# A change to a kernel

A Trainium2 kernel in raw Bass. Each change is traced through the code before it is run; then its result is given, and at the end why.

## The inputs

From the reference program:

~~~python
D_MODEL = 2048
BATCH = 1
SEQ = 256
DEPTH = 1
DEC_BATCH = 8
DEC_SEQ = 8
PAST_LEN = 256
PAGE_SIZE = 128
F32 = jnp.float32
N_META = 16
RMS_EPS = 1e-6
M_H = 4
M_DK = 128
M_DV = 256
M_CHUNK = 64
F_BIAS_INIT = 3.0
A_H = 8
A_DH = 128
IDX_H = 16
IDX_D = 64
TOPK_MAX = 256
Q_BLOCK = 128
REL_BUCKETS = 32
REL_MAX_DIST = 128
PEER_H = 8
PEER_DQ = 256
N_KEYS = 128
N_EXPERTS = N_KEYS * N_KEYS
PEER_TOPK = 16
PEER_BLOCK = 128
IN_SPLITS = (M_H * M_DK, M_H * M_DK, M_H * M_DV, M_H * M_DV, M_H, M_H,
             A_H * A_DH, A_H * A_DH, A_H * A_DH, IDX_H * IDX_D, IDX_D, IDX_H)
P_IN = sum(IN_SPLITS)
MIX = M_H * M_DV + A_H * A_DH
kernel_name = 'mlstm_dsa_peer_hybrid_step'
_drawn_inputs = setup_inputs
def setup_inputs(seed: int = 0) -> dict:
    key = jax.random.key(seed)
    ks = jax.random.split(key, 24)
    n_pages = PAST_LEN // PAGE_SIZE
    n_used = DEC_BATCH * n_pages
    n_pool = n_used + max(1, n_used // 4)
    def nrm(k, shape, s):
        return jax.random.normal(k, shape, F32) * s
    page_table = jax.random.permutation(ks[8], n_pool)[:n_used].reshape(DEC_BATCH, n_pages).astype(jnp.int32)
    return {
        'x_prompt': nrm(ks[0], (BATCH, SEQ, D_MODEL), 1.0),
        'x_sample': nrm(ks[1], (DEC_BATCH, DEC_SEQ, D_MODEL), 1.0),
        'cache_k': nrm(ks[2], (DEPTH, n_pool, PAGE_SIZE, A_H, A_DH), 1.0),
        'cache_v': nrm(ks[3], (DEPTH, n_pool, PAGE_SIZE, A_H, A_DH), 1.0),
        'cache_kidx': nrm(ks[4], (DEPTH, n_pool, PAGE_SIZE, IDX_D), 1.0),
        'state_C': nrm(ks[5], (DEPTH, DEC_BATCH, M_H, M_DK, M_DV), 0.1),
        'state_n': nrm(ks[6], (DEPTH, DEC_BATCH, M_H, M_DK), 0.1),
        'state_m': nrm(ks[7], (DEPTH, DEC_BATCH, M_H), 1.0),
        'page_table': page_table,
        'meta_tokens': nrm(ks[9], (N_META, D_MODEL), 1.0),
        'rel_bias': nrm(ks[10], (REL_BUCKETS, A_H), 0.5),
        'final_norm_g': 1.0 + nrm(ks[11], (D_MODEL,), 0.02),
        'norm1_g': 1.0 + nrm(ks[12], (DEPTH, D_MODEL), 0.02),
        'w_in': nrm(ks[13], (DEPTH, D_MODEL, P_IN), D_MODEL ** -0.5),
        'b_i': nrm(ks[14], (DEPTH, M_H), 0.1),
        'b_f': F_BIAS_INIT + nrm(ks[15], (DEPTH, M_H), 0.1),
        'mh_norm_g': 1.0 + nrm(ks[16], (DEPTH, M_H * M_DV), 0.02),
        'w_out': nrm(ks[17], (DEPTH, MIX, D_MODEL), MIX ** -0.5),
        'norm2_g': 1.0 + nrm(ks[18], (DEPTH, D_MODEL), 0.02),
        'peer_wq': nrm(ks[19], (DEPTH, D_MODEL, PEER_H * PEER_DQ), D_MODEL ** -0.5),
        'peer_k1': nrm(ks[20], (DEPTH, PEER_H, N_KEYS, PEER_DQ // 2), (PEER_DQ // 2) ** -0.5),
        'peer_k2': nrm(ks[21], (DEPTH, PEER_H, N_KEYS, PEER_DQ // 2), (PEER_DQ // 2) ** -0.5),
        'peer_u': nrm(ks[22], (DEPTH, N_EXPERTS, D_MODEL), D_MODEL ** -0.5),
        'peer_v': nrm(ks[23], (DEPTH, N_EXPERTS, D_MODEL), PEER_H ** -0.5),
    }
def setup_inputs(seed=0):
    import zlib
    import numpy as np
    out = dict(_drawn_inputs(seed))
    spreads = {}
    factors = {'final_norm_g': 8.423, 'b_f': 8.0, 'mh_norm_g': 3.107, 'norm2_g': 3.274}
    for name, (base, spread) in spreads.items():
        noise = np.random.default_rng([zlib.crc32(name.encode()), seed]).standard_normal(out[name].shape)
        drawn = base * np.exp(spread * noise) if base else spread * noise
        out[name] = __import__('jax').numpy.asarray(drawn.astype(out[name].dtype))
    for name, factor in factors.items():
        out[name] = (out[name] * factor).astype(out[name].dtype)
    return out
~~~

## The kernel

This version passes the check below. Parts that the changes do not touch are left out, as marked.

~~~python
from contextlib import ExitStack
import numpy as np
import concourse.bass as bass
from concourse import mybir
ALU = mybir.AluOpType
ACT = mybir.ActivationFunctionType
F32 = mybir.dt.float32
I32 = mybir.dt.int32
U32 = mybir.dt.uint32
FR = mybir.dt.float32r
AX_X = mybir.AxisListType.X
P = 128
D = 2048
KC = D // P
META, SEQ, SB, ST = 16, 256, 8, 8
TP = META + SEQ
TS = SB * ST
T = TP + TS
N = SEQ + TS
MH, DK, DV = 4, 128, 256
AH, DH = 8, 128
IH, ID = 16, 64
# ... lines 23 to 25 left out
KS = PAST + ST
QW = AH * ST // 2
# ... lines 28 to 30 left out
BUCKETS = 32
EPS = 1e-6
NEG = -1.0e30
GONE = -3.0e38
C_MQ, C_MK, C_MV, C_MO = 0, 512, 1024, 2048
C_IG, C_FG = 3072, 3076
C_AQ, C_AK, C_AV, C_IQ, C_IK, C_IW = 3080, 4104, 5128, 6152, 7176, 7240
J_MQ, J_MK, J_MV, J_MO, J_AQ, J_AK, J_AV, J_IQ = 0, 4, 8, 16, 24, 32, 40, 48
NJ = 56
# ... lines 40 to 43 left out
NAT = [(0, 128), (128, 128), (256, 16), (TP, TS)]
XTILES = [(0, 128), (128, 128), (256, 80)]
NTILES = [(0, 128), (128, 128), (256, 64)]
BTW = 400
# ... lines 48 to 53 stand in the diff
LD = 256
SMALL_LOADS = 11
SM_W = (128, 80)
SM = 208
def bucket_of(rel):
    rel = np.maximum(rel, 0)
    half = BUCKETS // 2
    nf = np.maximum(rel, 1).astype(np.float32)
    scale = np.float32(np.log(128 / half))
    large = half + (np.log(nf / np.float32(half)).astype(np.float32) / scale * np.float32(BUCKETS - half)).astype(np.int32)
    return np.where(rel < half, rel, np.minimum(large, BUCKETS - 1))
def constants():
    p = np.arange(P)
    out = {}
    out["ident"] = np.eye(P)
    out["ones"] = np.ones((P, P))
    out["iota"] = np.tile(np.arange(P), (P, 1))
# ... lines 71 to 80 stand in the diff
    out["spread_h"] = np.arange(IH)[:, None] == (p // ST)[None]
    out["same_t"] = (p % ST)[:, None] == np.tile(np.arange(ST), SB)[None]
    ht = np.arange(AH * ST)
# ... lines 84 to 88 left out
    at, packed, col = {}, [], 0
    for name, a in out.items():
        at[name] = (col, a.shape)
# ... lines 92 to 94 left out
def plan_jobs():
    jobs = []
    for i in range(3):
# ... lines 98 to 113 stand in the diff
        for h in range(AH + 3):
            jobs += [("aL", i, h)] if h < AH else []
            jobs += [("sI", h)] if h < SB and i else []
# ... lines 117 to 123 stand in the diff
            if 0 <= at_ < SB:
                jobs.append(((key, at_), lane % 6))
# ... lines 126 to 136 left out
    order, home, turn, used = {}, {}, {}, [0] * 8
    for n, (key, b) in enumerate(jobs):
# ... lines 139 to 141 left out
def build(nc, a, o, consts, const_at):
    JOB, HOME, TURN = plan_jobs()
    ctx = ExitStack()
    base = 16512
    def at(name, offset, shape, dt=F32):
        return nc.alloc_sbuf_tensor_at(name, shape, dt, offset=base + offset, align_bytes=4)
    def sem(name):
        return ctx.enter_context(nc.semaphore(name))
# ... lines 150 to 152 left out
    TOTAL = sum(ROUNDS)
# ... lines 154 to 160 left out
        part, k = n // KC, n % KC
# ... lines 162 to 166 left out
        def full_rows(w, part, rows_=range(KC)):
# ... lines 168 to 479 left out
    def tail_vector(dve, link):
# ... lines 481 to 622 left out
        def beside():
            point[0] += 1
            last = min(rounds_by(point[0]), TOTAL)
# ... lines 626 to 648 left out
    with ctx:
# ... lines 650 to 652 left out
        gcol = at("gcol", 1536, [P, 56])
        rms1 = at("rms1", 5888, [P, 6])
        small = 7232
        PR = 29696
        CH = T * 4
        projT = at("projT", PR, [P, NJ, T])
        xnat = at("xnat", PR, [P, 3, D])
        WR = PR + NJ * CH
        wring = [at(f"wring{s}", WR + s * 16384, [P, KC, LD]) for s in range(2)]
# ... lines 662 to 667 stand in the diff
        mk_nat = at("mk_nat", WR + 16448, [P, 4, MH * DK])
# ... lines 669 to 677 left out
        def const(name):
            c, shape = const_at[name]
            return c1[0:shape[0], c - NC0:c - NC0 + shape[1]]
        C0 = [at(f"C0_{s}", WR + s * 8224, [P, SB, DV + 1]) for s in range(2)]
        rows = 20992
        mrow = at("mrow", rows, [MH, T])
        rrow = at("rrow", rows + CH, [MH, T])
        crow = at("crow", rows + 2 * CH, [MH, T])
        wrow = at("wrow", rows + 3 * CH, [MH, T])
# ... lines 687 to 698 left out
        cc = WR + 31232
        ccol = at("ccol", cc, [P, 4, MH])
        ecol = at("ecol", cc + 64, [P, 3, MH])
        keep = [at(f"keep{i}", 1792 + 1088 * i, [P, TP]) for i in range(2)]
# ... lines 703 to 710 stand in the diff
        pages = at("pages", small + 40, [1, SB * 2], I32)
        nrow = at("nrow", small + 104, [SB * MH, P])
        relb = at("relb", small + 616, [BUCKETS, AH])
        npr = at("npr", small + 648, [P, MH])
# ... lines 715 to 735 stand in the diff
        bt = at("bt", 8192, [P, AH, BTW])
        logit = [at(f"logit{s}", PR + 1088 * s, [P, TP]) for s in range(3)]
# ... lines 738 to 767 left out
        TK = 124928
# ... lines 769 to 779 left out
        ssq = at("ssq", TK + 3040, [P, 4])
# ... lines 781 to 796 left out
        bank = [ctx.enter_context(nc.psum_tensor(f"bank{i}", [P, 512], F32)) for i in range(8)]
        accs = [bank[4:8], bank[0:4], bank[4:8]]
        rb_dram = nc.dram_tensor("rb_dram", (AH, RW), F32).ap()
        bank_free = [sem(f"bank_free{i}") for i in range(8)]
        mm_ready = sem("mm_ready")
        S = {n: sem(n) for n in (
            "const_in", "ki_sent", "v_sent", "m_sent", "nsa_done", "small_in", "x_in0", "x_in1", "x_in2", "g1_in", "mean_done", "rms_done",
# ... lines 804 to 810 stand in the diff
            "best_done", "gate_exp", "e_done", "wk_used", "wk_hi", "wk_lo", "lhs_hi", "lhs_lo", "xr_in", "g2_in", "keys_in", "norm_sq", "norm_ms", "norm_rms",
# ... lines 812 to 817 left out
        def take(eng, key):
            eng.wait_ge(mm_ready, JOB[key] + 1)
            return bank[HOME[key]]
        def give(ins, key):
            return ins.then_inc(bank_free[HOME[key]], 1)
        def evacuated(eng, key):
            eng.wait_ge(bank_free[HOME[key]], TURN[key] + 1)
        def banks_idle(eng, key, which=range(8)):
# ... lines 826 to 835 left out
        scale_k = float(DK) ** -0.5
# ... lines 837 to 841 left out
        def _(sp):
# ... lines 843 to 971 left out
        def _(pe):
            def open_bank(key):
                if TURN[key]:
                    pe.wait_ge(bank_free[HOME[key]], TURN[key])
                return bank[HOME[key]]
            def close(mm):
                mm.then_inc(mm_ready, 1)
            def flip(out_, in_, rows):
                return pe.transpose(out_, in_, ident[0:rows, 0:rows])
# ... lines 981 to 1036 left out
                pe.wait_ge(S[name], count)
            b = open_bank(("natki",))
# ... lines 1039 to 1109 stand in the diff
                t0 = META + P * i
                if i:
                    close(pe.matmul(open_bank(("wrep",))[:, 0:TS], const("spread_h"), iwT[:, TP:T], start=True, stop=True))
# ... lines 1113 to 1190 left out
        def _(act):
            steps = [0]
            def link(ins):
                steps[0] += 1
                ins.then_inc(S["act_step"], 1)
                act.wait_ge(S["act_step"], steps[0])
# ... lines 1197 to 1238 left out
            for n in range(TILES + 2):
# ... lines 1240 to 1246 left out
                if n == 4:
                    act.wait_ge(S["gates"], 1)
                    link(nc.scalar.activation(tmp[:], tmp[:], ACT.Exp, scale=-1.0))
                    nc.scalar.activation(tmp[:], tmp[:], ACT.Ln, bias=1.0).then_inc(S["gates_ln"], 1)
                elif n == 9:
                    act.wait_ge(S["rows_done"], 1)
                    nc.scalar.activation(erow[:], mrow[:], ACT.Exp, scale=-1.0)
                    nc.scalar.activation(wrow[:, TP:T], wrow[:, TP:T], ACT.Exp).then_inc(S["rows_exp"], 1)
                elif n == 38:
# ... lines 1256 to 1265 stand in the diff
                        act.wait_ge(S[f"natk_sent{q % 2}"], 16 * i)
# ... lines 1267 to 1283 stand in the diff
                        k = i * AH + h
                        act.wait_ge(S["logit_done"], k + 1)
                        nc.scalar.activation(logit[k % 3][:], logit[k % 3][:], ACT.Exp, bias=st[:, k % 2:k % 2 + 1], scale=-1.0,
                                             accum_out=st[:, 2 + k % 2:3 + k % 2]).then_inc(S["exp_done"], 1)
# ... lines 1288 to 1303 left out
            nc.scalar.copy(lh[:], mixA[:]).then_inc(S["lhs_hi"], 1)
            for q in range(SB + 1):
                if q < SB:
                    act.wait_ge(S["logitS_done"], q + 1)
                    nc.scalar.activation(logitS[q % 2][:], logitS[q % 2][:], ACT.Exp, bias=stS[:, q % 2:q % 2 + 1],
                                         accum_out=stS[:, 2 + q % 2:3 + q % 2]).then_inc(S["expS_done"], 1)
# ... lines 1310 to 1324 left out
        def _(pool):
            def fill_queries(q):
                cells_ = qpad[:, q % NQ, :].rearrange("p (h x) -> p h x", x=QW + ST)[:, :, 0:ST]
                nc.gpsimd.tensor_copy(cells_, projT[:, J_AQ:J_AQ + AH, TP + ST * q:TP + ST * q + ST]).then_inc(S["qpad_done"], 1)
            evacuated(pool, ("gcols",))
            pool.wait_ge(S["proj_mm"], TILES)
            nc.gpsimd.memset(mv_nat[:, :, :, DV:DV + 1], 1.0).then_inc(S["ones_set"], 1)
# ... lines 1332 to 1334 left out
            for n in range(2):
                rows_ = slice(ID * n, ID * n + ID)
                for c in range(IH // 2):
                    ins = nc.gpsimd.tensor_copy(iqz[rows_, :, (2 * c + n) * ST:(2 * c + n + 1) * ST],
                                                projT[rows_, J_IQ + c, TP:T].rearrange("p (b t) -> p b t", t=ST))
# ... lines 1340 to 1351 stand in the diff
                pool.wait_ge(S[f"c_sent{s}"], 32)
            for q in range(SB):
                if q >= 2:
                    take(pool, ("sL", q - 2))
                nc.gpsimd.tensor_copy(kT[q % 2][:, :, PAST:KS], projT[:, J_AK:J_AK + AH, TP + ST * q:TP + ST * q + ST]).then_inc(S["knew_done"], 1)
# ... lines 1357 to 1360 left out
        def _(dve):
            steps = [0]
            def link(ins):
                steps[0] += 1
                ins.then_inc(S["vec_step"], 1)
                dve.wait_ge(S["vec_step"], steps[0])
            def row_scale(i):
# ... lines 1368 to 1370 left out
                nc.vector.tensor_scalar(r, r, 1.0 / D, EPS, ALU.mult, ALU.add).then_inc(S["mean_done"], 1)
# ... lines 1372 to 1374 left out
                nc.vector.scalar_tensor_tensor(xnat[0:w, i, :], xnat[0:w, i, :], s, g1[0:w, :], ALU.mult, ALU.mult).then_inc(S["xn_done"], 1)
# ... lines 1376 to 1410 left out
            def index_sum(i, h):
# ... lines 1412 to 1415 left out
                else:
                    ins = nc.vector.scalar_tensor_tensor(keep[i][:], relu[k % 3][:], wcol[:, i, h:h + 1], keep[i][:], ALU.mult, ALU.add)
# ... lines 1418 to 1434 left out
            for n in range(TILES + 2):
# ... lines 1436 to 1444 left out
                        give(nc.vector.tensor_copy(brow[:, c * (RW // 2):(c + 1) * (RW // 2)], b[0:AH, 0:RW // 2]), ("bias", c))
# ... lines 1446 to 1454 left out
                elif n == 7:
                    gate_rows()
# ... lines 1457 to 1462 stand in the diff
                    evacuated(dve, ("wcol",))
                if IX_FIRST < n <= IX_FIRST + IH:
                    for k in (2 * (n - 1 - IX_FIRST), 2 * (n - 1 - IX_FIRST) + 1):
                        index_sum(*divmod(k, IH))
# ... lines 1467 to 1571 stand in the diff
            give(nc.vector.tensor_copy(nout[:], b[0:SB * MH, P:2 * P]), ("nout",))
            for i in range(2):
# ... lines 1574 to 1580 left out
                for h in range(AH + 1):
                    if h < AH:
# ... lines 1583 to 1588 left out
                        nc.vector.tensor_tensor_reduce(logit[k % 3][:], logit[k % 3][:], keep[i][:], -1.0, -GONE, ALU.add, ALU.min,
                                                       st[:, k % 2:k % 2 + 1]).then_inc(S["logit_done"], 1)
# ... lines 1591 to 1680 left out
~~~

## The check

Each version is built for the chip and then run in the instruction-level simulator with its race detector on. The run must end, and the outputs must be finite and agree with the reference within bounds. A version can fail by a data race, a semaphore race, a deadlock, NaN or inf, wrong values, a read of memory that it has not written, or a refusal by the build. The simulator fills memory that was never written with NaN and refuses most reads of bytes that still belong to an earlier tile.

## Change 1, to the kernel above

~~~diff
--- before.py
+++ after.py
@@ -48,6 +48,8 @@
 RW = 528
 NG, ND, NW, NF, NH = 4, 4, 6, 6, 4
 NQ = 3
+DCELLS = [(0, 0, 256), (256, 96, 160), (416, 224, 32)]
+DW, DS = 512, 448
 HD = 1024
 HSTEPS = 6
 POINTS_B = 2 * KC + 3 + 4 + 2 * KC + 1 + 8
@@ -71,10 +73,13 @@
     s = np.arange(TP)
     out["causal_p"] = np.stack([np.where(s[None] <= META + 128 * i + p[:, None], 0, NEG) for i in range(2)], 1).reshape(P, -1)
     t = META + np.arange(SEQ)
-    out["decay_p"] = np.stack([np.where(c + p[:, None] <= t[None], 0, NEG) for c, _ in NAT[:3]], 1).reshape(P, -1)
     r = np.arange(TS)
     same = r[:, None] // ST == r[None] // ST
-    out["decay_s"] = np.where(same & (r[:, None] <= r[None]), 0, NEG)
+    cells = []
+    for j, (_, t0, w) in enumerate(DCELLS):
+        cells.append(np.where((p[:, None] < NAT[j][1]) & (NAT[j][0] + p[:, None] <= t[None, t0:t0 + w]), 0, NEG))
+    cells.append(np.where(same & (r[:, None] <= r[None]), 0, NEG)[p % TS])
+    out["decay_m"] = np.concatenate(cells, 1)
     ks = np.arange(KS)
     out["causal_s"] = np.where(ks[None] <= PAST + (r % ST)[:, None], 0, NEG)
     out["head_row"] = (np.arange(MH)[:, None, None] == np.arange(MH)[None, :, None]).repeat(P, 2).reshape(MH, -1)
@@ -98,16 +103,24 @@
         jobs += [("x", i, q) for q in range(KC // 4)]
     early = [(key, n % 8) for n, key in enumerate(jobs)] + [(("gcols",), 4), (("bias", 0), 5), (("bias", 1), 6)] + [(("bt", h), 4 + h % 4) for h in range(AH)]
     early += [(("wcol",), 4)] + [(("ix", *divmod(k, IH)), 4 + (k + 1) % 4) for k in range(2 * IH)]
-    jobs = [("natki",)]
-    jobs += [("nat", i, q) for i in range(4) for q in range(7)]
-    jobs += [("cols",), ("n0",), ("bs",)]
+    jobs = [(("natki",), 7), (("cols",), 5)]
+    free = [2, 3, 5, 6, 7]
+    jobs += [(("nat", i, q), free[(2 * i + q) % 5]) for i in range(4) for q in range(2)]
+    cells = lambda h: [(("mR", h), 0), (("sW", h), 4), (("mS", h), 1)]
+    turns = lambda h: [(("mT", h), 6), (("sT", h), 7)]
+    jobs += cells(0)
+    jobs += [(("nat", i, q), free[(5 * i + q + 1) % 5]) for i in range(4) for q in range(2, 7)]
+    jobs += [(("n0",), 5), (("bs",), 6)]
+    jobs += cells(1)
     for h in range(MH):
-        jobs += [("mR", h)] + [("mS", h, j) for j in range(3)]
-        jobs += [("sR", h), ("sW", h), ("sS", h)]
-        jobs += [("mN", h, 0), ("mN", h, 1), ("mC", h), ("sN", h), ("mT", h, 0), ("mT", h, 1)]
-        for b in range(SB):
-            jobs += [("sC", h, b)]
-        jobs += [("sT", h)]
+        jobs += [(("mN", h, 0), 2), (("mN", h, 1), 3)]
+        jobs += turns(h - 1) if h else []
+        jobs += [(("mC", h), 4), (("sN", h), 5)]
+        jobs += [(("sC", h, n * SB // 2 + p), ((6, 7), (0, 1))[p % 2][n]) for p in range(SB // 2) for n in range(2)]
+        jobs += cells(h + 2) if h + 2 < MH else []
+    jobs += turns(MH - 1)
+    early += jobs
+    jobs = [("nout",)]
     jobs += [("nout",)]
     for i in range(2):
         jobs += [("wrep",)] if i else []
@@ -117,7 +130,7 @@
             jobs += [("aP", i, h - 2)] if 2 <= h < AH + 2 else []
             jobs += [("sScore",)] if h == AH and i else []
             jobs += [("aO", i, h - 3)] if h >= 3 else []
-    jobs = early + [(key, n % 8) for n, key in enumerate(jobs)]
+    jobs = early + [(key, (n + 2) % 8) for n, key in enumerate(jobs)]
     lane = 0
     for q in range(SB + 2):
         for key, at_ in (("sL", q), ("sP", q - 1)):
@@ -662,6 +675,7 @@
         mixA, mixB = [at(f"mix{n}", WR + 33024 + 8192 * n, [P, KC, P]) for n in range(2)]
         mixC = at("mixC", WR + 33024 + 16384, [P, KC, TS])
         mix = (mixA, mixB, mixC)
+        mixAB = at("mixAB", WR + 33024, [P, 2, KC, P])
         NR = WR + 33024 + KC * CH
         mv_nat = at("mv_nat", NR, [P, 4, MH, DV + 1])
         av_nat = at("av_nat", NR + 16448, [P, 4, AH * DH])
@@ -703,8 +717,13 @@
         wcol = at("wcol", 3968, [P, 2, IH])
         top8 = at("top8", 4096, [P, 8])
         n0 = at("n0", cc + 240, [P, SB, MH])
-        abc = at("abc", cc + 368, [P, SB])
+        abc = [at(f"abc{s}", 136640 + 80 + 32 * s, [P, SB]) for s in range(2)]
         st = at("st", cc + 400, [P, 8])
+        denS = at("denS", 136640, [P, 3])
+        den = at("den", 136640 + 16, [P, 3])
+        ssqm = at("ssqm", 136640 + 32, [P, 3])
+        rmsr = at("rmsr", 136640 + 48, [P, 3])
+        epsc = at("epsc", 136640 + 64, [P, 1])
         bi = at("bi", small, [MH, 1])
         bf = at("bf", small + 4, [MH, 1])
         m0 = at("m0", small + 8, [MH, SB])
@@ -715,21 +734,19 @@
         nsa = at("nsa", small + 664, [P, SB * MH])
         nout = at("nout", WR + 33024 + 20480, [SB * MH, P])
         ML = PR + J_MV * CH
-        decay = at("decay", ML, [P, 3, SEQ])
-        gated = at("gated", ML + 3072, [P, 3, SEQ])
-        hnorm = [at(f"hnorm{s}", ML + 6144 + 1024 * s, [P, DV]) for s in range(2)]
-        kw = at("kw", ML + 8192, [P, 3, DK])
-        cout = at("cout", ML + 9728, [P, DV])
+        decay = at("decay", ML, [P, DW])
+        gated = [at(f"gated{s}", ML + 2048 + 2048 * s, [P, DW]) for s in range(2)]
+        kw = [at(f"kw{s}", ML + 6144 + 1536 * s, [P, 3, DK]) for s in range(2)]
+        cout = at("cout", ML + 9216, [P, DV])
         AV = PR + J_AV * CH
-        qz = at("qz", AV, [P, SB * (TS + ST)])
-        kwz = at("kwz", AV + 2304, [TS, SB, DK])
+        qz = [at(f"qz{s}", AV + 1280 * s, [P, SB, TS // 2 + ST]) for s in range(2)]
+        kwz = [at(f"kwz{s}", AV + 2560 + 2048 * s, [P, SB // 2, DK]) for s in range(2)]
+        hnorm = at("hnorm", AV + 6656, [P, 2, DV])
+        hnormS = at("hnormS", 4128, [TS, DV])
+        sqj = [at(f"sqj{i}", o_, [P, DV]) for i, o_ in enumerate((6016, NR + 36128))]
+        sqjS = at("sqjS", 136784, [TS, DV])
         relu = [at(f"relu{s}", AV + 6400 + s * 1088, [P, TP]) for s in range(3)]
-        hnormS = at("hnormS", AV + 6400, [TS, DV])
-        decayS = at("decayS", WR + 54016, [TS, TS])
-        gatedS = at("gatedS", WR + 54272, [TS, TS])
         TS0 = NR + 32832
-        sqS = at("sqS", TS0 + 3296, [TS, DV])
-        stM = at("stM", TS0 + 4320, [TS, 3])
         MX = WR + 33024
         natk = [at(f"natk{s}", MX + s * 2048, [P, 512]) for s in range(2)]
         nki = at("nki", MX + 8320, [P, 4, ID])
@@ -804,7 +821,7 @@
             "gate_rows", "bhot_in", "bt_in", "act_step", "vec_step", "square", "square_used",
             "rnorm_sqrt", "rnorm_done", "xn_done", "xnh_done", "xnl_done", "w_hi", "w_lo", "w_in0", "w_in1",
             "proj_mm", "proj_lo", "proj_hi", "gates", "gates_ln", "rows_done", "rows_exp", "ones_set",
-            "decay_done", "kw_done", "hn", "ssq", "rms", "cout_sent", "c_in0", "c_in1", "c_sent0", "c_sent1",
+            "decay_exp", "kw_done", "den_done", "rms", "n_in", "hs_set", "cout_sent", "c_in0", "c_in1", "c_sent0", "c_sent1",
             "qz_zero", "kwz_done", "natk_sent0", "natk_sent1", "out_sent", "row_sent", "relu_used", "logit_done",
             "exp_done", "prob_done", "iqz_zero", "iqz_done", "ki_in", "iqz_half", "sO_done", "pz_zero", "knew_done", "wz_done", "keepS_done",
             "qpad_zero", "qpad_done", "k_in0", "k_in1", "v_in0", "v_in1", "v_in2", "logitS_done", "expS_done", "probS_done",
@@ -1039,71 +1056,106 @@
             for i, (c, w) in enumerate(NAT):
                 mm = flip(b[0:w, ID * i:ID * i + ID], ikT[0:ID, c:c + w], ID)
             close(mm)
-            for i, (c, w) in enumerate(NAT):
-                for q, j in enumerate((J_MV, J_MV + 4, J_AV, J_AV + 4, J_AK, J_AK + 4, J_MK)):
-                    b = open_bank(("nat", i, q))
-                    for n in range(4):
-                        mm = flip(b[0:w, n * P:(n + 1) * P], projT[:, j + n, c:c + w], P)
-                    close(mm)
+            def columns(b, c0_, row, j):
+                c, w = NAT[j]
+                return flip(b[0:w, c0_:c0_ + MH], row[:, c:c + w], MH)
             b = open_bank(("cols",))
             pe.wait_ge(S["rows_done"], 1)
             pe.wait_ge(S["rows_exp"], 1)
-            for j, (c, w) in enumerate(NAT):
-                mm = flip(b[0:w, MH * j:MH * j + MH], crow[:, c:c + w], MH)
+            for j in range(4):
+                mm = columns(b, MH * j, crow, j)
             for j, (c, w) in enumerate(NTILES):
                 mm = flip(b[0:w, 16 + MH * j:16 + MH * j + MH], erow[:, META + c:META + c + w], MH)
             close(mm)
+            def natural(i, q):
+                c, w = NAT[i]
+                j = (J_MV, J_MV + 4, J_AV, J_AV + 4, J_AK, J_AK + 4, J_MK)[q]
+                b = open_bank(("nat", i, q))
+                for n in range(4):
+                    mm = flip(b[0:w, n * P:(n + 1) * P], projT[:, j + n, c:c + w], P)
+                close(mm)
+            def head_cells(h):
+                sel = const("head_row")[:, h * P:(h + 1) * P]
+                key, query = projT[:, J_MK + h, :], projT[:, J_MQ + h, :]
+                b = open_bank(("mR", h))
+                for at_, t0, w in DCELLS:
+                    pe.matmul(b[:, at_:at_ + w], sel, rrow[:, META + t0:META + t0 + w], start=True, stop=True)
+                close(pe.matmul(b[:, DS:DW], sel, rrow[:, TP:T], start=True, stop=True))
+                b = open_bank(("sW", h))
+                close(pe.matmul(b[:, 0:TS], sel, wrow[:, TP:T], start=True, stop=True))
+                b = open_bank(("mS", h))
+                for (at_, t0, w), (c, rows_) in zip(DCELLS, ((0, P), (P, P), (2 * P, T - 2 * P))):
+                    pe.matmul(b[0:rows_, at_:at_ + w], key[:, c:c + rows_], query[:, META + t0:META + t0 + w], start=True, stop=True)
+                close(pe.matmul(b[0:TS, DS:DW], key[:, TP:T], query[:, TP:T], start=True, stop=True))
+            def head_turn(h):
+                b = open_bank(("mT", h))
+                for i in range(2):
+                    evacuated(pe, ("mN", h, i))
+                for i in range(2):
+                    for c in range(2):
+                        mm = flip(b[:, (2 * i + c) * P:(2 * i + c + 1) * P], hnorm[:, i, c * P:(c + 1) * P], P)
+                close(mm)
+                b = open_bank(("sT", h))
+                evacuated(pe, ("sN", h))
+                for c in range(2):
+                    mm = flip(b[:, c * TS:(c + 1) * TS], hnormS[:, c * P:(c + 1) * P], TS)
+                close(mm)
+            for i in range(4):
+                for q in range(2):
+                    natural(i, q)
+            head_cells(0)
+            for i in range(4):
+                for q in range(2, 7):
+                    natural(i, q)
             close(flip(open_bank(("n0",))[:, 0:SB * MH], nrow[:], SB * MH))
             close(pe.matmul(open_bank(("bs",))[0:AH * ST, 0:KS], const("flip_t"), bs_raw[:], start=True, stop=True))
+            head_cells(1)
             for h in range(MH):
                 s = h % 2
-                sel = const("head_row")[:, h * P:(h + 1) * P]
-                close(pe.matmul(open_bank(("mR", h))[:, 0:SEQ], sel, rrow[:, META:TP], start=True, stop=True))
-                for j in range(3):
-                    c, w = NAT[j]
-                    b = open_bank(("mS", h, j))
-                    close(pe.matmul(b[0:w, 0:SEQ], projT[:, J_MK + h, c:c + w], projT[:, J_MQ + h, META:TP], start=True, stop=True))
-                close(pe.matmul(open_bank(("sR", h))[:, 0:TS], sel, rrow[:, TP:T], start=True, stop=True))
-                close(pe.matmul(open_bank(("sW", h))[:, 0:TS], sel, wrow[:, TP:T], start=True, stop=True))
-                b = open_bank(("sS", h))
-                close(pe.matmul(b[0:TS, 0:TS], projT[:, J_MK + h, TP:T], projT[:, J_MQ + h, TP:T], start=True, stop=True))
                 for i in range(2):
                     b = open_bank(("mN", h, i))
-                    for j in range(2 + i):
-                        w = NAT[j][1]
-                        evacuated(pe, ("mS", h, j))
-                        mm = pe.matmul(b[:, 0:DV + 1], gated[0:w, j, P * i:P * i + P], mv_nat[0:w, j, h, :], start=(j == 0), stop=(j == 1 + i))
+                    if i == 0:
+                        evacuated(pe, ("mS", h))
+                    pe.matmul(b[:, 0:DV + 1], gated[s][:, P * i:P * i + P], mv_nat[:, 0, h, :], start=True, stop=False, skip_group_check=True)
+                    if i == 0:
+                        mm = pe.matmul(b[96:P, 0:DV + 1], gated[s][:, 256:288], mv_nat[:, 1, h, :], start=False, stop=True, skip_group_check=True)
+                    else:
+                        pe.matmul(b[:, 0:DV + 1], gated[s][:, 288:416], mv_nat[:, 1, h, :], start=False, stop=False, skip_group_check=True)
+                        mm = pe.matmul(b[96:P, 0:DV + 1], gated[s][0:META, 416:448], mv_nat[0:META, 2, h, :], start=False, stop=True, skip_group_check=True)
                     close(mm)
+                if h:
+                    head_turn(h - 1)
                 b = open_bank(("mC", h))
                 pe.wait_ge(S["kw_done"], h + 1)
                 for j in range(3):
                     w = NAT[j][1]
-                    mm = pe.matmul(b[:, 0:DV + 1], kw[0:w, j, :], mv_nat[0:w, j, h, :], start=(j == 0), stop=(j == 2))
+                    mm = pe.matmul(b[:, 0:DV + 1], kw[s][0:w, j, :], mv_nat[0:w, j, h, :], start=(j == 0), stop=(j == 2))
                 close(mm)
                 b = open_bank(("sN", h))
                 pe.wait_ge(S[f"c_in{s}"], 16 * (h // 2 + 1))
-                evacuated(pe, ("sW", h))
-                for q in range(SB):
-                    pe.matmul(b[0:TS, 0:DV + 1], qz[:, q * TS:(q + 1) * TS], C0[s][:, q, :], start=(q == 0), stop=False)
-                evacuated(pe, ("sS", h))
-                close(pe.matmul(b[0:TS, 0:DV + 1], gatedS[:], mv_nat[0:TS, 3, h, :], start=False, stop=True))
-                for i in range(2):
-                    b = open_bank(("mT", h, i))
-                    pe.wait_ge(S["hn"], 3 * h + i + 1)
-                    for c in range(2):
-                        mm = flip(b[:, c * P:(c + 1) * P], hnorm[i][:, c * P:(c + 1) * P], P)
-                    close(mm)
-                for q in range(SB):
-                    b = open_bank(("sC", h, q))
-                    pe.wait_ge(S["kwz_done"], h + 1)
-                    close(pe.matmul(b[:, 0:DV + 1], kwz[:, q, :], mv_nat[0:TS, 3, h, :], start=True, stop=True))
-                b = open_bank(("sT", h))
-                pe.wait_ge(S["hn"], 3 * h + 3)
-                for c in range(2):
-                    mm = flip(b[:, c * TS:(c + 1) * TS], hnormS[:, c * P:(c + 1) * P], TS)
+                pe.wait_ge(S["n_in"], h + 1)
+                halves_ = [b[TS // 2 * n:TS // 2 * n + TS // 2, 0:DV + 1] for n in range(2)]
+                wide = qz[s][:].rearrange("p b x -> p (b x)")
+                for q in range(SB // 2):
+                    for n in range(2):
+                        at_ = n * SB // 2 * (TS // 2 + ST) + q * TS // 2
+                        pe.matmul(halves_[n], wide[:, at_:at_ + TS // 2], C0[s][:, n * SB // 2 + q, :], start=(q == 0), stop=False, skip_group_check=True)
+                for n in range(2):
+                    mm = pe.matmul(halves_[n], gated[s][0:TS, DS + TS // 2 * n:DS + TS // 2 * n + TS // 2], mv_nat[0:TS, 3, h, :],
+                                   start=False, stop=True, skip_group_check=True)
                 close(mm)
+                pe.wait_ge(S["kwz_done"], 2 * h + 2)
+                for p in range(SB // 2):
+                    for n in range(2):
+                        half = slice(TS * n, TS * n + TS)
+                        b = open_bank(("sC", h, n * SB // 2 + p))
+                        close(pe.matmul(b[:, 0:DV + 1], kwz[s][half, p, :], mv_nat[half, 3, h, :], start=True, stop=True))
+                if h + 2 < MH:
+                    head_cells(h + 2)
+            head_turn(MH - 1)
             b = open_bank(("nout",))
             pe.wait_ge(S["nsa_done"], MH)
+            evacuated(pe, ("mC", MH - 1))
             flip(b[0:MH, 0:P], npr[:], P)
             close(flip(b[0:SB * MH, P:2 * P], nsa[:], P))
             for i in range(2):
@@ -1256,10 +1308,24 @@
                     name, count = evacuated_by(2 + SLOTS.index(J_MO + 7))
                     act.wait_ge(S[name], count)
                     link(nc.scalar.activation(projT[:, J_MO:J_MO + 8, META:T], projT[:, J_MO:J_MO + 8, META:T], ACT.Sigmoid))
+            def decay_exp(h):
+                evacuated(act, ("mR", h))
+                for j, (at_, _, w) in enumerate(DCELLS):
+                    rows_ = NAT[j][1]
+                    nc.scalar.activation(decay[0:rows_, at_:at_ + w], decay[0:rows_, at_:at_ + w], ACT.Exp, bias=ccol[0:rows_, j, h:h + 1])
+                nc.scalar.activation(decay[:, DS:DW], decay[:, DS:DW], ACT.Exp, bias=ccol[:, 3, h:h + 1]).then_inc(S["decay_exp"], 1)
+            def keys_weighted(h):
+                act.wait_ge(S["decay_exp"], h + 1)
+                for j, (at_, _, w) in enumerate(DCELLS):
+                    rows_ = NAT[j][1]
+                    ins = nc.scalar.activation(kw[h % 2][0:rows_, j, :], mk_nat[0:rows_, j, h * DK:(h + 1) * DK], ACT.Copy, scale=decay[0:rows_, at_ + w - 1:at_ + w])
+                ins.then_inc(S["kw_done"], 1)
             b = take(act, ("natki",))
             for i, (_, w) in enumerate(NAT):
                 ins = nc.scalar.copy(nki[0:w, i, :], b[0:w, ID * i:ID * i + ID])
             give(ins, ("natki",))
+            evacuated(act, ("cols",))
+            decay_exp(0)
             for i, (_, w) in enumerate(NAT):
                 for q in (2, 3, 4, 5):
                     if q >= 4 and i:
@@ -1267,17 +1333,24 @@
                     b = take(act, ("nat", i, q))
                     dst = av_nat[0:w, i, (q - 2) * 512:(q - 1) * 512] if q < 4 else natk[q % 2][0:w, :]
                     give(nc.scalar.copy(dst, b[0:w, :]), ("nat", i, q))
+            evacuated(act, ("nat", 2, 6))
+            keys_weighted(0)
+            act.wait_ge(S["hs_set"], 1)
             for h in range(MH):
-                evacuated(act, ("mR", h))
-                nc.scalar.activation(decay[:, 0:2, :], decay[:, 0:2, :], ACT.Exp)
-                nc.scalar.activation(decay[0:META, 2, :], decay[0:META, 2, :], ACT.Exp).then_inc(S["decay_done"], 1)
-                evacuated(act, ("sR", h))
-                nc.scalar.activation(decayS[:], decayS[:], ACT.Exp).then_inc(S["decay_done"], 1)
+                if h + 1 < MH:
+                    decay_exp(h + 1)
+                    keys_weighted(h + 1)
+                act.wait_ge(S["den_done"], 2 * h + 1)
                 for i in range(2):
-                    act.wait_ge(S["ssq"], 3 * h + i + 1)
-                    nc.scalar.activation(st[:, 4 + i:5 + i], st[:, 4 + i:5 + i], ACT.Sqrt).then_inc(S["rms"], 1)
-                act.wait_ge(S["ssq"], 3 * h + 3)
-                nc.scalar.activation(stM[:, 2:3], stM[:, 2:3], ACT.Sqrt).then_inc(S["rms"], 1)
+                    nc.scalar.activation(sqj[i][:], take(act, ("mN", h, i))[:, 0:DV], ACT.Square, scale=den[:, i:i + 1], accum_out=ssqm[:, i:i + 1])
+                b = take(act, ("mC", h))
+                if h:
+                    act.wait_ge(S["cout_sent"], 16 * h)
+                nc.scalar.copy(cout[:], b[:, 0:DV])
+                give(nc.scalar.copy(npr[:, h:h + 1], b[:, DV:DV + 1]), ("mC", h))
+                act.wait_ge(S["den_done"], 2 * h + 2)
+                link(nc.scalar.activation(sqjS[:], take(act, ("sN", h))[0:TS, 0:DV], ACT.Square, scale=den[0:TS, 2:3], accum_out=ssqm[0:TS, 2:3]))
+                nc.scalar.activation(ssqm[:], ssqm[:], ACT.Sqrt, scale=1.0 / DV, bias=epsc[:]).then_inc(S["rms"], 1)
             for i in range(2):
                 for h in range(AH + 3):
                     if h < AH:
@@ -1340,12 +1413,29 @@
                 ins.then_inc(S["iqz_half"], 1)
                 pool.wait_ge(S["iqz_half"], n + 1)
             evacuated(pool, ("nat", 3, 3))
-            nc.gpsimd.memset(qz[:], 0.0).then_inc(S["qz_zero"], 1)
+            nc.gpsimd.memset(qz[0][:], 0.0)
+            nc.gpsimd.memset(qz[1][:], 0.0).then_inc(S["qz_zero"], 1)
+            def sample_keys(h):
+                if h >= 2:
+                    evacuated(pool, ("sC", h - 2, SB - 1))
+                pool.wait_ge(S["decay_exp"], h + 1)
+                for n in range(2):
+                    half = slice(TS * n, TS * n + TS)
+                    ends = decay[half, DS + TS // 2 * n:DS + TS // 2 * n + TS // 2].rearrange("p (b t) -> p b t", t=ST)[:, :, ST - 1:ST]
+                    keys_ = mk_nat[half, 3, h * DK:(h + 1) * DK].rearrange("p (a k) -> p a k", a=1)
+                    nc.gpsimd.tensor_tensor(kwz[h % 2][half, :, :], keys_.to_broadcast([TS, SB // 2, DK]), ends.to_broadcast([TS, SB // 2, DK]),
+                                            ALU.mult).then_inc(S["kwz_done"], 1)
+                    pool.wait_ge(S["kwz_done"], 2 * h + n + 1)
+            evacuated(pool, ("nat", 3, 6))
+            pool.wait_ge(S["qz_zero"], 1)
+            sample_keys(0)
             nc.gpsimd.memset(qpad[:], 0.0).then_inc(S["qpad_zero"], 1)
             nc.gpsimd.memset(pz[:], 0.0).then_inc(S["pz_zero"], 1)
             pool.wait_ge(S["qpad_zero"], 1)
             for q in range(NQ):
                 fill_queries(q)
+            for h in range(1, MH):
+                sample_keys(h)
             evacuated(pool, ("nout",))
             nc.gpsimd.tensor_copy(kiT[:, :, PAST:KS], ikT[:, TP:T].rearrange("p (b t) -> p b t", t=ST)).then_inc(S["iqz_done"], 1)
             for s in range(2):
@@ -1457,6 +1547,11 @@
                 elif 10 <= n < 10 + AH:
                     b = take(dve, ("bt", n - 10))
                     give(nc.vector.tensor_copy(bt[:, n - 10, :], b[:, 0:BTW]), ("bt", n - 10))
+                elif 48 <= n < 56:
+                    if n == 48:
+                        dve.wait_ge(S["act_step"], 2)
+                    slot_ = projT[:, J_MO + n - 48, META:T]
+                    link(nc.vector.tensor_scalar(slot_, slot_, gcol[:, n:n + 1], None, ALU.mult))
                 elif n == IX_FIRST:
                     b = take(dve, ("wcol",))
                     give(nc.vector.tensor_copy(wcol[:], b[:, 0:2 * IH].rearrange("p (i h) -> p i h", i=2)), ("wcol",))
@@ -1467,105 +1562,121 @@
                 top = n - 1 - IX_FIRST - IH // 2
                 if 0 < top <= 2 * (TOPK_P // 8):
                     best_eight(*divmod(top - 1, TOPK_P // 8))
+            nc.vector.memset(epsc[:], EPS)
+            nc.vector.memset(ssqm[:], 1.0).then_inc(S["hs_set"], 1)
+            mask = const("decay_m")
+            def head_decay(h):
+                b = take(dve, ("mR", h))
+                if h:
+                    dve.wait_ge(S["kw_done"], h)
+                    dve.wait_ge(S["kwz_done"], 2 * h)
+                give(nc.vector.tensor_tensor(decay[:], b[:], mask, ALU.add), ("mR", h))
+            def sample_queries(h):
+                b = take(dve, ("sW", h))
+                nc.vector.tensor_copy(abc[h % 2][:], b[:, 0:TS].rearrange("p (b t) -> p b t", t=ST)[:, :, ST - 1])
+                give(nc.vector.tensor_tensor(qz[h % 2][:, :, 0:ST], projT[:, J_MQ + h, TP:T].rearrange("p (b t) -> p b t", t=ST),
+                                             b[:, 0:TS].rearrange("p (b t) -> p b t", t=ST), ALU.mult), ("sW", h))
+            def head_gate(h):
+                dve.wait_ge(S["decay_exp"], h + 1)
+                b = take(dve, ("mS", h))
+                last = DCELLS[2][0]
+                nc.vector.scalar_tensor_tensor(gated[h % 2][:, 0:last], b[:, 0:last], scale_k, decay[:, 0:last], ALU.mult, ALU.mult)
+                give(nc.vector.scalar_tensor_tensor(gated[h % 2][0:TS, last:DW], b[0:TS, last:DW], scale_k, decay[0:TS, last:DW], ALU.mult, ALU.mult), ("mS", h))
+            def normalizer(h, i, e, rows_, cells, sums_):
+                for b, c in zip(sums_, cells):
+                    col = b[0:rows_, DV:DV + 1]
+                    ins = nc.vector.tensor_scalar(den[0:rows_, c:c + 1], col, -1.0, None, ALU.mult)
+                link(ins)
+                for b, c in zip(sums_, cells):
+                    ins = nc.vector.tensor_tensor(denS[0:rows_, c:c + 1], den[0:rows_, c:c + 1], b[0:rows_, DV:DV + 1], ALU.max)
+                link(ins)
+                part = slice(cells[0], cells[-1] + 1)
+                link(nc.vector.tensor_tensor(denS[0:rows_, part], denS[0:rows_, part], e, ALU.max))
+                nc.vector.reciprocal(den[0:rows_, part], denS[0:rows_, part]).then_inc(S["den_done"], 1)
+            def head_norm(h):
+                dve.wait_ge(S["rms"], h + 1)
+                link(nc.vector.reciprocal(rmsr[:], ssqm[:]))
+                for i in range(2):
+                    ins = nc.vector.tensor_scalar(hnorm[:, i, :], bank[HOME["mN", h, i]][:, 0:DV], den[:, i:i + 1], rmsr[:, i:i + 1], ALU.mult, ALU.mult)
+                    give(ins, ("mN", h, i))
+                ins = nc.vector.tensor_scalar(hnormS[:], bank[HOME["sN", h]][0:TS, 0:DV], den[0:TS, 2:3], rmsr[0:TS, 2:3], ALU.mult, ALU.mult)
+                give(ins, ("sN", h))
+            def mix_in(h):
+                if h == 0:
+                    for n in range(2):
+                        dve.wait_ge(S[f"natk_sent{n}"], 64)
+                    dve.wait_ge(S["ki_sent"], 64)
+                b = take(dve, ("mT", h))
+                give(nc.vector.tensor_tensor(mixAB[:, :, 2 * h:2 * h + 2, :], b[:].rearrange("p (i c t) -> p i c t", i=2, c=2),
+                                             projT[:, J_MO + 2 * h:J_MO + 2 * h + 2, META:TP].rearrange("p c (i t) -> p i c t", i=2), ALU.mult), ("mT", h))
+                b = take(dve, ("sT", h))
+                give(nc.vector.tensor_tensor(mixC[:, 2 * h:2 * h + 2, :], b[:, 0:2 * TS].rearrange("p (c t) -> p c t", c=2),
+                                             projT[:, J_MO + 2 * h:J_MO + 2 * h + 2, TP:T], ALU.mult), ("sT", h))
+            def states(h, p):
+                s = h % 2
+                for q in (p, SB // 2 + p):
+                    b = take(dve, ("sC", h, q))
+                    give(nc.vector.scalar_tensor_tensor(C0[s][:, q, :], C0[s][:, q, :], abc[s][:, q:q + 1], b[:, 0:DV + 1], ALU.mult, ALU.add), ("sC", h, q))
+            def start_n(h):
+                nc.vector.tensor_copy(C0[h % 2][:, :, DV], n0[:, :, h]).then_inc(S["n_in"], 1)
             dve.wait_ge(S["ones_set"], 1)
+            b = take(dve, ("cols",))
+            for j, (_, w) in enumerate(NAT):
+                nc.vector.tensor_copy(ccol[0:w, j, :], b[0:w, MH * j:MH * j + MH])
+            nc.vector.tensor_copy(ccol[TS:P, 3, :], b[0:TS, 3 * MH:4 * MH])
+            for j, (_, w) in enumerate(NTILES):
+                ins = nc.vector.tensor_copy(ecol[0:w, j, :], b[0:w, 16 + MH * j:16 + MH * j + MH])
+            give(ins, ("cols",))
             for i, (_, w) in enumerate(NAT):
                 for q in (0, 1):
                     b = take(dve, ("nat", i, q))
-                    give(nc.vector.tensor_copy(mv_nat[0:w, i, 2 * q:2 * q + 2, 0:DV], b[0:w, :].rearrange("p (h e) -> p h e", h=2)), ("nat", i, q))
+                    src = b[0:w, :].rearrange("p (h e) -> p h e", h=2)
+                    if i == 3:
+                        nc.vector.tensor_copy(mv_nat[TS:P, i, 2 * q:2 * q + 2, 0:DV], src)
+                    give(nc.vector.tensor_copy(mv_nat[0:w, i, 2 * q:2 * q + 2, 0:DV], src), ("nat", i, q))
+            evacuated(dve, ("cols",))
+            dve.wait_ge(S["row_sent"], 16)
+            head_decay(0)
+            for i, (_, w) in enumerate(NAT):
                 b = take(dve, ("nat", i, 6))
+                if i == 3:
+                    nc.vector.tensor_scalar(mk_nat[TS:P, i, :], b[0:w, :], scale_k, None, ALU.mult)
                 give(nc.vector.tensor_scalar(mk_nat[0:w, i, :], b[0:w, :], scale_k, None, ALU.mult), ("nat", i, 6))
-            b = take(dve, ("cols",))
-            for j, (_, w) in enumerate(NAT):
-                nc.vector.tensor_copy(ccol[0:w, j, :], b[0:w, MH * j:MH * j + MH])
-            for j, (_, w) in enumerate(NTILES):
-                ins = nc.vector.tensor_copy(ecol[0:w, j, :], b[0:w, 16 + MH * j:16 + MH * j + MH])
-            give(ins, ("cols",))
-            evacuated(dve, ("cols",))
+                if i == 0:
+                    head_gate(0)
+            dve.wait_ge(S["qz_zero"], 1)
+            sample_queries(0)
             b = take(dve, ("n0",))
             give(nc.vector.tensor_copy(n0[:], b[:, 0:SB * MH].rearrange("p (b h) -> p b h", b=SB)), ("n0",))
             b = take(dve, ("bs",))
             give(nc.vector.tensor_copy(biasS[:], b[0:AH * ST, 0:KS]), ("bs",))
-            def head_output(b, rows_, cells, e, turn, key, ht, squares_):
-                s0, s1, s2 = cells
-                link(nc.vector.tensor_scalar(s1, b[0:rows_, DV:DV + 1], -1.0, None, ALU.mult))
-                link(nc.vector.tensor_tensor(s0, s1, b[0:rows_, DV:DV + 1], ALU.max))
-                link(nc.vector.tensor_tensor(s1, s0, e, ALU.max))
-                link(nc.vector.reciprocal(s0, s1))
-                give(nc.vector.tensor_scalar(ht[0:rows_, :], b[0:rows_, 0:DV], s0, None, ALU.mult), key)
-                evacuated(dve, key)
-                link(nc.vector.tensor_tensor_reduce(squares_[:], ht[0:rows_, :], ht[0:rows_, :], 1.0, 0.0, ALU.mult, ALU.add, s2))
-                nc.vector.tensor_scalar(s2, s2, 1.0 / DV, EPS, ALU.mult, ALU.add).then_inc(S["ssq"], 1)
-                dve.wait_ge(S["rms"], turn)
-                link(nc.vector.reciprocal(s0, s2))
-                nc.vector.tensor_scalar(ht[0:rows_, :], ht[0:rows_, :], s0, None, ALU.mult).then_inc(S["hn"], 1)
-            def mix_in(b, h, width, col, key):
-                for c in range(2):
-                    ins = nc.vector.scalar_tensor_tensor(mix[col // P][:, 2 * h + c, :], b[:, c * width:(c + 1) * width], gcol[:, 48 + 2 * h + c:49 + 2 * h + c],
-                                                         projT[:, J_MO + 2 * h + c, META + col:META + col + width], ALU.mult, ALU.mult)
-                give(ins, key)
-            dve.wait_ge(S["row_sent"], 16)
-            dve.wait_ge(S["act_step"], 2)
-            dve.wait_ge(S["qz_zero"], 1)
             for name in ("n0", "bs"):
                 evacuated(dve, (name,))
-            mask = const("decay_p")
+            for h in range(2):
+                start_n(h)
             n_block = lambda tile: tile[:].rearrange("p (b x) -> p b x", x=TS + ST)[:, :, 0:ST]
             for h in range(MH):
                 s = h % 2
-                b = take(dve, ("mR", h))
-                for j in range(3):
-                    w = NAT[j][1]
-                    ins = nc.vector.scalar_tensor_tensor(decay[0:w, j, :], b[0:w, 0:SEQ], ccol[0:w, j, h:h + 1],
-                                                         mask[0:w, j * SEQ:(j + 1) * SEQ], ALU.add, ALU.add)
-                give(ins, ("mR", h))
-                b = take(dve, ("sR", h))
-                give(nc.vector.scalar_tensor_tensor(decayS[:], b[0:TS, 0:TS], ccol[0:TS, 3, h:h + 1], const("decay_s"), ALU.add, ALU.add), ("sR", h))
-                b = take(dve, ("sW", h))
-                nc.vector.tensor_copy(abc[:], b[:, 0:TS].rearrange("p (b t) -> p b t", t=ST)[:, :, ST - 1])
-                if h >= 2:
-                    dve.wait_ge(S[f"c_in{s}"], 16 * (h // 2 + 1))
-                nc.vector.tensor_copy(C0[s][:, :, DV], n0[:, :, h])
-                ins = nc.vector.tensor_tensor(n_block(qz), projT[:, J_MQ + h, TP:T].rearrange("p (b t) -> p b t", t=ST),
-                                              b[:, 0:TS].rearrange("p (b t) -> p b t", t=ST), ALU.mult)
-                give(ins, ("sW", h))
-                dve.wait_ge(S["decay_done"], 2 * h + 1)
-                for j in range(3):
-                    w = NAT[j][1]
-                    b = take(dve, ("mS", h, j))
-                    give(nc.vector.scalar_tensor_tensor(gated[0:w, j, :], b[0:w, 0:SEQ], scale_k, decay[0:w, j, :], ALU.mult, ALU.mult), ("mS", h, j))
-                for j in range(3):
-                    w = NAT[j][1]
-                    ins = nc.vector.tensor_scalar(kw[0:w, j, :], mk_nat[0:w, j, h * DK:(h + 1) * DK], decay[0:w, j, SEQ - 1:SEQ], None, ALU.mult)
-                ins.then_inc(S["kw_done"], 1)
-                dve.wait_ge(S["decay_done"], 2 * h + 2)
-                b = take(dve, ("sS", h))
-                give(nc.vector.scalar_tensor_tensor(gatedS[:], b[0:TS, 0:TS], scale_k, decayS[:], ALU.mult, ALU.mult), ("sS", h))
-                for q in range(SB):
-                    ins = nc.vector.tensor_scalar(kwz[:, q, :], mk_nat[0:TS, 3, h * DK:(h + 1) * DK],
-                                                  decayS[:, ST * q + ST - 1:ST * q + ST], None, ALU.mult)
-                ins.then_inc(S["kwz_done"], 1)
+                if h + 1 < MH:
+                    head_decay(h + 1)
+                    sample_queries(h + 1)
+                normalizer(h, 0, ecol[:, 0:2, h], P, (0, 1), [take(dve, ("mN", h, i)) for i in range(2)])
+                if h + 1 < MH:
+                    head_gate(h + 1)
                 if h:
-                    dve.wait_ge(S["cout_sent"], 16 * h)
-                for i in range(2):
-                    b = take(dve, ("mN", h, i))
-                    head_output(b, P, [st[:, n + i:n + i + 1] for n in (0, 2, 4)], ecol[:, i, h:h + 1], 3 * h + i + 1, ("mN", h, i), hnorm[i], cout)
-                b = take(dve, ("mC", h))
-                link(nc.vector.tensor_copy(cout[:], b[:, 0:DV]))
-                give(nc.vector.tensor_copy(npr[:, h:h + 1], b[:, DV:DV + 1]), ("mC", h))
-                b = take(dve, ("sN", h))
-                head_output(b, TS, [stM[:, n:n + 1] for n in range(3)], ecol[0:TS, 2, h:h + 1], 3 * h + 3, ("sN", h), hnormS, sqS)
-                if h == 0:
-                    for n in range(2):
-                        dve.wait_ge(S[f"natk_sent{n}"], 64)
-                    dve.wait_ge(S["ki_sent"], 64)
-                for i in range(2):
-                    mix_in(take(dve, ("mT", h, i)), h, P, P * i, ("mT", h, i))
-                for q in range(SB):
-                    b = take(dve, ("sC", h, q))
-                    give(nc.vector.scalar_tensor_tensor(C0[s][:, q, :], C0[s][:, q, :], abc[:, q:q + 1], b[:, 0:DV + 1], ALU.mult, ALU.add), ("sC", h, q))
+                    mix_in(h - 1)
+                normalizer(h, 2, ecol[0:TS, 2:3, h], TS, (2,), [take(dve, ("sN", h))])
+                for p in range(SB // 4):
+                    states(h, p)
+                head_norm(h)
+                for p in range(SB // 4, SB // 2):
+                    states(h, p)
                 evacuated(dve, ("sC", h, SB - 1))
                 nc.vector.tensor_copy(nsa[:].rearrange("p (b h) -> p b h", b=SB)[:, :, h], C0[s][:, :, DV]).then_inc(S["nsa_done"], 1)
-                mix_in(take(dve, ("sT", h)), h, TS, SEQ, ("sT", h))
+                if 2 <= h + 1 < MH:
+                    dve.wait_ge(S[f"c_in{1 - s}"], 16 * ((h + 1) // 2 + 1))
+                    start_n(h + 1)
+            mix_in(MH - 1)
             dve.wait_ge(S["cout_sent"], 16 * MH)
             b = take(dve, ("nout",))
             nc.vector.tensor_copy(nrow[0:MH, :], b[0:MH, 0:P])
~~~

### Trace

1. The diff, hunk by hunk.
- Constants: adds `DCELLS`, `DW = 512`, `DS = 448`. `decay_m` (512 columns) replaces `decay_p` and `decay_s`.
- `plan_jobs`: the mLSTM jobs get explicit banks and go into `early`. The rest restarts from `jobs = [("nout",)]` and is numbered `(n + 2) % 8`.
- Buffers: `mixAB` placed on the bytes of `mixA` and `mixB`, double `abc`, `gated`, `kw`, `qz`, `kwz`, packed `decay`, `hnorm`, `hnormS`, `sqj`, `sqjS`, and small cells at 136640.
- Semaphores: `decay_done`, `hn` and `ssq` go; `decay_exp`, `den_done`, `n_in` and `hs_set` come.
- PE: `natural`, `head_cells`, `head_turn`, and a pipelined head loop.
- ACT: `decay_exp`, `keys_weighted`, squares, square root, and evacuation of `mC`.
- Pool: two `qz` memsets and `sample_keys`.
- DVE: gain folded in at n 48..55, then the rewritten head loop.

2. Packed cells. Widths are 256 + 160 + 32 + 64 = 512 fp32, one 2 KiB bank. Does `head_decay` read all of `b[:]` after it is written? `sel` has 128 columns and four matmuls cover 0:256, 256:416, 416:448 and 448:512 on all 128 rows, so yes. In `mS`, rows are 128, 128, 80 and 64. The DVE reads `b[:, 0:416]` and `b[0:TS, 416:512]`; both are covered. Rows 16..63 of decay columns 416:448 keep mask-sized finite values, but the matmul uses only `gated[s][0:META, 416:448]`. Closed.

3. Partial-row accumulation. For i = 0 the first matmul has `start=True` on 128 rows, and the second adds to `b[96:P]` with `start=False`. Its lhsT is columns 256:288, queries 96..127. The Trainium skill's PSUM page says a matmul without the first flag adds where the bit is set, and the first matmul set all four quadrants. For i = 1, columns 288:416 are queries 128..255 and 416:448 are 224..255, which is rows 96..127. `sN` uses rows 0:32 and 32:64 as separate quadrants, each with its own start at q = 0. Closed.

4. `qz` windows. A block is 40 wide, and window q starts at 32q within its half. Block q starts at 40q, hence offset 8q: 0, 8, 16, 24. At q = 3 the window is 96..127 and the block 120..127; block 2 ends at 87. Only the right queries are nonzero. The upper half starts at 160 = 4*40. Closed.

5. PE dropped its wait on `sW`. Can `sN` read `qz` early? For h = 0 the DVE runs `head_gate(0)` before `sample_queries(0)`, so the `mS` wait is not enough. PE also waits `S["n_in"], h + 1`, and `start_n(0)` follows `sample_queries(0)` and the `n0` copy on the DVE. That increment carries it. For h = 2, `sample_queries(2)` runs in trip 1 ahead of `start_n(2)` at its end.

6. Reuse of the doubled tiles.
- Trip h writes `gated[(h+1)%2]`, last read by `sN(h-1)`, which the DVE took in trip h-1.
- `kw[(h+1)%2]` was last read by `mC(h-1)`, taken by ACT in trip h-1.
- `kwz` waits for `("sC", h - 2, SB - 1)`; the final pair in `states` is q = 3 then q = 7, so that release comes last.
- `decay` waits `kw_done >= h` and `kwz_done >= 2h`; its DVE readers are covered by the DVE's own waits in between, `evacuated` on `n0` and `bs` before `head_decay(1)` and the `link` waits before the later ones.
- `hnorm(h)` is written after `mix_in(h-1)` took both transposes.
No open access remains among these.

7. The `den` and `ssqm` exchange. In trip 0, `normalizer` raises `den_done` to 1, then 2. ACT squares the two `mN` banks after 1 and `sN` after 2, links, and raises `rms` to 1; `head_norm` waits for that. ACT cannot overwrite `ssqm` for h = 1 before `den_done` reaches 3, which the DVE issues after its reciprocal from `ssqm` was linked. `hs_set` orders the initial memsets. Closed.

8. Startup cycle check. ACT's `decay_exp(0)` waits for the DVE's release of `mR(0)`. The DVE reaches it after `cols` and the `nat` q = 0, 1 jobs, and PE issues exactly those, then `head_cells(0)`. ACT's later copies of q = 2..5 are not needed before that. No cycle here.

9. The job plan. Printed after the change: `early += jobs`, then `jobs = [("nout",)]`, then the unchanged context line `jobs += [("nout",)]`. Is the key listed twice? Yes: nothing stands between the lines, so `jobs` is `[("nout",), ("nout",)]`. With `(key, (n + 2) % 8)` the first copy gets bank 2 and the second bank 3.

10. What does a second entry do? `for n, (key, b) in enumerate(jobs)` fills `order`, `home` and `turn` with per-bank counts in `used`. Its body is left out, but every printed use requires `JOB` to be the number of earlier closes and `TURN` the number of earlier releases of the bank. A dictionary keeps the later entry: `HOME[nout] = 3`. PE has a single `b = open_bank(("nout",))` and a single `close`; the DVE gives it once, on bank 3. The bank 2 entry is counted with neither a close nor a release.

11. Following the numbers. Let N be the index of the first copy and k the real uses of bank 2 before it, the last being `mN(3,0)`. All k are released. `JOB[nout] = N + 1`, so `take` needs `mm_ready >= N + 2`. PE's single close brings N + 1; the next close, `aL(0,0)` on bank 4, supplies the missing one. `nout` is therefore merely read late.

12. Following trip i = 0 of the plan (no `wrep` or `sI`), as index n and bank:
- n2 `aL0` bank 4, n3 `aL1` bank 5, n4 `aL2` bank 6, n5 `aP0` bank 7
- n6 `aL3` bank 0, n7 `aP1` bank 1, n8 `aO(0,0)` bank 2

At n8, `TURN` is k + 1 because the phantom entry took turn k. `open_bank` does `pe.wait_ge(bank_free[HOME[key]], TURN[key])`, here `bank_free[2] >= k + 1`. Only k releases of bank 2 exist before this job, and its own release must follow its close. PE stops there permanently.

13. Can something else free it? `give` increments `bank_free[HOME[key]]`; for `nout` that is bank 3. Nobody takes a bank 2 job between `mN(3,0)` and `aO(0,0)`. Consumers of `aP1` also need one close more than PE has made, so they stall too. Even without the bank count, the final job's `take` would need one close beyond the total PE makes.

14. Remaining places. The SP block and the tenants of 136640, 6016 and `NR + 36128` are left out, so overlap there is undecided. `IX_FIRST` is left out, so whether the new n 48..55 branch meets the `IX_FIRST` branch is undecided as well. Pool's `tensor_tensor` touches SBUF only. Matmul operands at partition 64 have 64 rows on both sides.

15. Weighing. The head loop closes wherever it is visible. The doubled `("nout",)` entry is certain on every schedule: PE waits for a release of bank 2 that no instruction makes, early in the prompt attention. The forecast is a hang, with a small reserve for an unseen overlap reported earlier or an unseen line that drops duplicates.

Verdict before the run: it deadlocks (chance of passing: 4 in 100).

### Result

The version deadlocked.

~~~text
DeadlockException: Deadlock detected!
simulate(): machine quiescent with 28 timeline(s) still parked — deadlock:
  core 0 I-11776: parked on SemWait { wait: SyncWait { sync_type: semaphore, id: 108, ant_name: Some("mm_ready"), wait_mode: sem_ge_imm, wait_value: Some(164), wait_reg: None }, receive_overhead_ns: 11 }
  core 0 I-4464: parked on SemWait { wait: SyncWait { sync_type: semaphore, id: 102, ant_name: Some("bank_free2"), wait_mode: sem_ge_imm, wait_value: Some(13), wait_reg: None }, receive_overhead_ns: 12 }
  core 0 I-649: parked on SemWait { wait: SyncWait { sync_type: semaphore, id: 105, ant_name: Some("bank_free5"), wait_mode: sem_ge_imm, wait_value: Some(32), wait_reg: None }, receive_overhead_ns: 0 }
  core 0 I-8505: parked on SemWait { wait: SyncWait { sync_type: semaphore, id: 108, ant_name: Some("mm_ready"), wait_mode: sem_ge_imm, wait_value: Some(164), wait_reg: None }, receive_overhead_ns: 8 }
[cut]
~~~

## Why change 1 failed

Another version passed the same check. Against the failing version:

~~~diff
--- before.py
+++ after.py
@@ -120,7 +120,7 @@
         jobs += cells(h + 2) if h + 2 < MH else []
     jobs += turns(MH - 1)
     early += jobs
-    jobs = [("nout",)]
+    jobs = []
     jobs += [("nout",)]
     for i in range(2):
         jobs += [("wrep",)] if i else []
@@ -130,7 +130,7 @@
             jobs += [("aP", i, h - 2)] if 2 <= h < AH + 2 else []
             jobs += [("sScore",)] if h == AH and i else []
             jobs += [("aO", i, h - 3)] if h >= 3 else []
-    jobs = early + [(key, (n + 2) % 8) for n, key in enumerate(jobs)]
+    jobs = early + [(key, n % 8) for n, key in enumerate(jobs)]
     lane = 0
     for q in range(SB + 2):
         for key, at_ in (("sL", q), ("sP", q - 1)):
@@ -672,10 +672,10 @@
         xnat = at("xnat", PR, [P, 3, D])
         WR = PR + NJ * CH
         wring = [at(f"wring{s}", WR + s * 16384, [P, KC, LD]) for s in range(2)]
-        mixA, mixB = [at(f"mix{n}", WR + 33024 + 8192 * n, [P, KC, P]) for n in range(2)]
+        mixAB = at("mixAB", WR + 33024, [P, 2, KC, P])
+        mixA, mixB = mixAB[:, 0], mixAB[:, 1]
         mixC = at("mixC", WR + 33024 + 16384, [P, KC, TS])
         mix = (mixA, mixB, mixC)
-        mixAB = at("mixAB", WR + 33024, [P, 2, KC, P])
         NR = WR + 33024 + KC * CH
         mv_nat = at("mv_nat", NR, [P, 4, MH, DV + 1])
         av_nat = at("av_nat", NR + 16448, [P, 4, AH * DH])
~~~

`jobs = [("nout",)]` is followed by the unchanged `jobs += [("nout",)]`, so the plan holds the key twice while PE has one `open_bank(("nout",))` and one `close`. From the printed lists, 156 jobs precede it, so the two entries are 156 and 157. Bank 2 has 12 real uses before them: 2 `x`, 2 early `nat`, 4 `nat` with q = 4 and 4 `mN(h, 0)`. The first `nout` entry takes turn 12 there and no instruction ever releases it. `aO(0,0)`, entry 164 on bank 2, therefore has TURN 13. PE waits for `bank_free2` at 13 with only 12 releases possible, as the message says. PE has closed 156 + 1 + 6 = 163 jobs. `aP(0,1)` is entry 163 and needs `mm_ready` 164, likely the two parked takers.

The rule comes from the code: each planned entry needs exactly one close and one release. The dictionary bodies are left out, but 13 and 164 fit the last entry winning.

`jobs = []` removes the phantom and cures the fault. `n % 8` instead of `(n + 2) % 8` only rotates the banks. The `mixAB` hunk has no part in the message.

A chip would hang too (not run): the Trainium skill's page on debugging hangs names unsatisfiable semaphore waits as a cause.

The trace in hindsight. Steps 9 to 12 decided it. Recounting gives k = 12 and N = 156, so step 12's `bank_free[2] >= k + 1` is the message's 13, and step 13's missing close for `aP1` is its 164. 

Step 5 leaves out h = 1: `n_in` reaches 2 before `sample_queries(1)`. The wait on `("mS", 1)` covers it, since `head_gate(1)` follows on the DVE.

Steps 10 and 11 rested on the left-out dictionary body, which the two values support. Step 14's doubts about overlaps and `IX_FIRST` are in the passing version too, and it passed; that settles them for the check only, not for a chip. The wait on `bank_free5` at 32 was not traced; it is likely downstream.

To carry over. When a change rewrites part of a job plan that derives semaphore counts from list positions, read the seam with the unchanged lines and check that each planned key appears once for each close and release in the engine code.
